# Transformer block with grouped-query and neighbourhood attention for two sequences

A Trainium2 kernel in Tile, and a series of changes to it. Each change is traced through the code, then its result is given.

The kernel runs one transformer block over a 512-token and a 1024-token sequence: modulated normalisation, projections, grouped-query attention in `gqa`, neighbourhood attention in `na`, gated merging and a feed-forward part. Most phases are Python generators that yield progress values, and `weave` always advances the generator with the smallest value, which fixes the order in which code is emitted. Where `mm3` or `mm3s` is used, float32 operands are split into `hi` and `lo` F32R parts and their products summed in PSUM by three matmuls, while ScalarE and VectorE evacuate and GpSimd takes some elementwise work. The softmax reciprocals are stored to the DRAM scratch slices `za` and `zb` and loaded back broadcast over 64 partitions into `zr`. Tile follows every tile's accesses and inserts the waits, and each tag's `bufs` bounds how many of its tiles hold slots.

## The inputs

The reference program's inputs, by name, type and shape:

~~~text
x_prompt: float32 [1, 512, 1024]
x_sample: float32 [1, 1024, 1024]
c_prompt: float32 [1, 1024]
c_sample: float32 [1, 1024]
w_ada: float32 [1, 1024, 6144]
b_ada: float32 [1, 6144]
w_in: float32 [1, 1024, 4352]
q_norm_a: float32 [1, 64]
k_norm_a: float32 [1, 64]
rpb_b: float32 [1, 8, 15, 31]
w_out_a: float32 [1, 512, 1024]
w_out_b: float32 [1, 512, 1024]
w_out: float32 [1, 1024, 1024]
ln_mix_g: float32 [1, 1024]
ln_mix_b: float32 [1, 1024]
w_ff1: float32 [1, 1024, 4096]
w_ff2: float32 [1, 4096, 1024]
ln_ff_g: float32 [1, 1024]
ln_ff_b: float32 [1, 1024]
~~~

## The kernel

This version passes the check below. Parts that the changes do not touch are left out, as marked.

~~~python
from contextlib import ExitStack
from functools import partial
import numpy as np
import concourse.bass as bass
import concourse.tile as tile
from concourse import mybir
from concourse.masks import make_identity
from concourse._compat import with_exitstack
F32 = mybir.dt.float32
F32R = mybir.dt.float32r
BF16 = mybir.dt.bfloat16
AF = mybir.ActivationFunctionType
ALU = mybir.AluOpType
AX = mybir.AxisListType
P = 128
D = 1024
KT = D // P
CH = 512
TT = CH // P
GW = 64
HD = 64
FF = 4096
ALPHA = 2.0 ** 0.25
EPS = 1e-6
KC0 = (0, 8, 24, 32)
RPB_W = 1009
NM = 26
MK = 3
LN = 0.35
AHEAD = 1
GQ = (0.55, 0.58)
AT = (1.02, 0.96)
LEAD = (0.06, 0.1)
NLEAD = (0.1, 0.16)
GAP = 8
HP = 1000
NEG = -1e30
class Kern:
    def __init__(self, ctx, tc, a):
        self.ctx, self.tc, self.nc, self.a = ctx, tc, tc.nc, a
    @staticmethod
    def weave(*gens):
        live = [[0.0, i, g] for i, g in enumerate(gens)]
        while live:
            e = min(live)
            try:
                e[0] = next(e[2]) or 0.0
            except StopIteration:
                live.remove(e)
    @staticmethod
    def share(g, total):
        for i, _ in enumerate(g):
            yield (i + 1.0) / total
    @staticmethod
    def coarse(g):
        for x in g:
            if x is not None:
                yield x
    def in_order(self, *gens):
        with self.tc.manual_schedule(engines={mybir.EngineType.PE}):
            self.weave(*gens)
    @staticmethod
    def primed(g):
        first = next(g)
        def rest():
            yield first
            yield from g
        return rest()
    @staticmethod
    def chain(*parts):
        total, done = float(sum(w for _, w in parts)), 0.0
        for g, w in parts:
            for x in g:
                yield (done + w * x) / total
            done += w
    def pool(self, name, side="left", bufs=1, **kw):
        st = ExitStack()
        p = st.enter_context(self.tc.tile_pool(name=name, bufs=bufs, side=side, reuse_waits="tile", **kw))
        return p, st
    def wunit(self, src, pool=None, tag="", bufs=4, gain=None, raws=None, engine=None):
        nc = self.nc
        if raws:
            raw = raws.tile([P, D], F32, tag="raw", name="raw", bufs=6)
        else:
            raw = self.W.tile([P, D], F32, tag="wraw", name="wraw", bufs=3)
        nc.sync.dma_start(raw, src)
        if gain is not None:
            nc.gpsimd.tensor_tensor(raw, raw, gain, op=ALU.mult)
        hi = (pool or self.W).tile([P, D], F32R, tag="whi" + tag, name="whi", bufs=bufs)
        lo = (pool or self.W).tile([P, D], F32R, tag="wlo" + tag, name="wlo", bufs=bufs)
        nc.scalar.activation(hi, raw, AF.Copy)
        (engine or nc.vector).tensor_tensor(lo, raw, hi, op=ALU.subtract)
        return hi, lo
    def stream(self, srcs, ahead=AHEAD, **kw):
        srcs, units = list(srcs), []
        for i in range(len(srcs)):
            while len(units) < min(i + 1 + ahead, len(srcs)):
                units.append(self.wunit(srcs[len(units)], **kw))
            yield units[i]
    def load_twice(self, dst, src):
        for h in range(2):
            self.nc.sync.dma_start(dst[h * 64:(h + 1) * 64].bitcast(F32), src)
    def mm3(self, out, l, r, start, stop):
        mm = self.nc.tensor.matmul
        mm(out, l[0], r[0], start=start, stop=False)
        mm(out, l[0], r[1], start=False, stop=False)
        mm(out, l[1], r[0], start=False, stop=stop)
    def mm3s(self, out, l, r, start, stop):
        mm = self.nc.tensor.matmul
        for i, (x, y) in enumerate(((l[0], r[0]), (l[0], r[1]), (l[1], r[0]))):
            mm(out, x, y, start=start and i == 0, stop=stop and i == 2)
            if self.small:
                self.small.pop(0)()
            yield
    def drain(self):
        while self.small:
            self.small.pop(0)()
    def dps(self):
        self.nd += 1
        return self.psD[self.nd % len(self.psD)].tile([P, CH], F32, tag="D", name="D")
    def rstd(self, pool, out, var, scale, n):
        for _ in self.rstd_steps(pool, out, var, scale, n):
            pass
    def rstd_steps(self, pool, out, var, scale, n):
        nc = self.nc
        ve = pool.tile([P, n], F32, tag="rs_v", name="rs_v", bufs=4)
        t = pool.tile([P, n], F32, tag="rs_t", name="rs_t", bufs=4)
        nc.vector.tensor_scalar(ve, var, scale, EPS, op0=ALU.mult, op1=ALU.add)
        nc.gpsimd.tensor_tensor(out, ve, self.mhalf[:, :n], op=ALU.pow)
        yield
        self.tc.keep_in_program_order(nc.vector.tensor_tensor(t, out, out, op=ALU.mult))
        nc.vector.tensor_tensor(t, t, ve, op=ALU.mult)
        nc.vector.tensor_scalar(t, t, -0.5, 1.5, op0=ALU.mult, op1=ALU.add)
        nc.vector.tensor_tensor(out, out, t, op=ALU.mult)
    def ln_row(self, pool, mv, xt):
        nc = self.nc
        st = pool.tile([P, 2, 6], F32, tag="bn_st", name="bn_st", bufs=4)
        for h in range(2):
            nc.vector.bn_stats(st[:, h, :], xt[:, h * 512:(h + 1) * 512])
        nc.vector.bn_aggr(mv, st)
    def ln_steps(self, pool, xts, tag, out, n=TT):
        mv = pool.tile([P, n, 2], F32, tag="mv" + tag, name="mv", bufs=2)
        rs = pool.tile([P, n], F32, tag="rs" + tag, name="rs", bufs=2)
        out.extend((mv, rs))
        for i in range(n):
            self.ln_row(pool, mv[:, i, :], xts[i])
            if i == n - 1:
                self.rstd(pool, rs, mv[:, :, 1], 1.0, n)
            yield
    def ln_stats(self, pool, xts, tag):
        out = []
        for _ in self.ln_steps(pool, xts, tag, out, len(xts)):
            pass
        return out
    def mod_tile(self, *args, **kw):
        for x in self.mod_steps(*args, **kw):
            pass
        return x
    def mod_steps(self, pool, xns, s, sh0, sc0, kt, vector=False):
# ... lines 160 to 165 left out
        u = pool.tile([P, CH], F32, tag="uf", name="uf", bufs=3)
# ... lines 167 to 172 left out
    def setup(self):
# ... lines 174 to 176 left out
        C = self.C
        self.W, W_st = self.pool("wts")
        self.ctx.enter_context(W_st)
        self.dr = self.ctx.enter_context(tc.tile_pool(name="dr", bufs=1, space=bass.MemoryType.DRAM))
        self.ident = C.tile([P, P], F32, name="ident")
        make_identity(nc, self.ident)
        self.mhalf = C.tile([P, 40], F32, name="mhalf")
        nc.vector.memset(self.mhalf, -0.5)
        self.modc = C.tile([P, 2, 48], F32, name="modc")
        self.bcol = C.tile([P, 48], F32, name="bcol")
    def mod_pool(self):
        self.cpool, self.csb_st = self.pool("csb")
        self.csb = self.cpool.tile([P, 2, D], F32, name="csb")
    def mod_first(self, pool, xns, upool, U):
        nc, a = self.nc, self.a
        ct = pool.tile([P, KT, 2], F32, name="ct")
        sg = pool.tile([P, KT, 2], F32, name="sg")
        cs = pool.tile([P, KT, 4], F32R, name="cs")
# ... lines 195 to 203 left out
        def sums(b):
            ps = self.dps()
            for h in range(2):
                for i, w in enumerate(unit(2 * b + h)):
                    for k in range(4):
                        nc.tensor.matmul(ps[0:4, 0:256], cs[:, h * 4 + k, :], w[:, k * 256:(k + 1) * 256],
                                         start=h == 0 and i == 0 and k == 0, stop=h == 1 and i == 1 and k == 3)
            return ps
        ahead = sums(0)
        yield
        for b in range(KT):
# ... lines 215 to 217 left out
            row = pool.tile([4, 256], F32, tag="mrow", name="mrow", bufs=2)
# ... lines 219 to 229 left out
        for s in range(2):
            cb = pool.tile([P, D], F32, tag="cb", name="cb", bufs=1)
# ... lines 232 to 234 left out
    def mod_column(self, nt, w, pool):
        for s in range(2):
            junk = pool.tile([P, D], BF16, tag="junk", name="junk", bufs=1)
            self.nc.vector.tensor_tensor_reduce(junk, w, self.csb[:, s, :], 1.0, 0.0, ALU.mult, ALU.add,
                                                accum_out=self.modc[:, s, nt:nt + 1])
    def mod_rest(self, n0, n1):
        for nt in range(n0, n1):
            w = self.W.tile([P, D], F32, tag="wraw", name="wraw", bufs=3)
            self.nc.sync.dma_start(w, self.a["wada"][nt - 16])
            self.mod_column(nt, w, self.cpool)
            yield (nt + 1.0 - n0) / (n1 - n0)
    def mod_finish(self, pool):
# ... lines 247 to 253 left out
        for s in range(2):
            for gi, c0 in ((0, 16), (1, 40)):
                ps = self.dps()
                nc.tensor.transpose(ps[0:8, 0:P], self.modc[:, s, c0:c0 + 8], self.ident)
                g = pool.tile([8, P], F32, tag="grow", name="grow", bufs=2)
                nc.vector.tensor_copy(g, ps[0:8, 0:P])
                d = self.dr.tile([D], F32, name=f"grow_{s}_{gi}")
                nc.sync.dma_start(d.rearrange("(n p) -> n p", p=P), g)
                self.grow[s, gi] = d
    def u_load(self, ch, pool, t):
        seq, t0 = ch
        xt = pool.tile([P, D], F32, tag="xt", name="xt", bufs=8)
        self.nc.sync.dma_start(xt, self.x[seq][t0 + t * P:t0 + (t + 1) * P, :])
        return xt
    def u_norm(self, xts, pool):
        ln = []
        for _ in self.ln_steps(pool, xts, "u", ln):
            yield
        mv, rs = ln
        for t in range(TT):
            self.nc.vector.tensor_scalar(xts[t], xts[t], mv[:, t, 0:1], rs[:, t:t + 1], op0=ALU.subtract, op1=ALU.mult)
            yield
    def u_tile(self, *args):
        for _ in self.u_steps(*args):
            pass
    def u_steps(self, seq, xns, pool, upool, U, kt):
        nc = self.nc
        for u in self.mod_steps(pool, xns, seq, 0, 8, kt, seq == 0):
            if u is None:
                yield
        uh = upool.tile([P, CH], F32R, tag="uh", name="uh")
        ul = upool.tile([P, CH], F32R, tag="ul", name="ul")
        nc.scalar.activation(uh, u, AF.Copy)
        nc.vector.tensor_tensor(ul, u, uh, op=ALU.subtract)
        U.append((uh, ul))
        yield
    def tokmajor(self, U, ws, kper, n, ps):
        ps.extend(self.dps() for _ in range(TT))
        nu = KT // kper
# ... lines 293 to 303 left out
    def wstats(self, hi_lo, U, out):
        hi, lo = hi_lo
        ps = self.dps()
        for k in range(KT):
            yield from self.mm3s(ps, (hi[:, k * P:(k + 1) * P], lo[:, k * P:(k + 1) * P]), U[k], k == 0, k == KT - 1)
        out.append(ps)
    def wstat(self, hi_lo, Us):
        hi, lo = hi_lo
        ps = [self.dps() for _ in Us]
        for c, U in enumerate(Us):
            for k in range(KT):
                self.mm3(ps[c], (hi[:, k * P:(k + 1) * P], lo[:, k * P:(k + 1) * P]), U[k], k == 0, k == KT - 1)
        return ps
    def stack(self, pool, src, dsts, scale=None, perm=False):
        nc = self.nc
        for j in range(2):
            t = pool.tile([P, CH], F32R, tag="stk", name="stk", bufs=5)
# ... lines 321 to 333 left out
    def rope_norm(self, pool, rq, rk):
        nc = self.nc
        rs, steps = [], []
        for xs, nh in ((rq, 8), (rk, 2)):
            n = TT * nh
            ss = pool.tile([P, n], F32, tag=f"ss{nh}", name="ss", bufs=1)
            rs.append(pool.tile([P, n], F32, tag=f"rsr{nh}", name="rsr", bufs=1))
            for t in range(TT):
                q = pool.tile([P, 512], F32, tag="rt", name="rt", bufs=2)[:, :nh * HD]
# ... lines 343 to 352 left out
    def rope(self, pool, rq, nh, rs, cg, sg):
# ... lines 354 to 357 left out
        t2 = pool.tile([P, 512], F32, tag="rt", name="rt", bufs=2)[:, :n]
# ... lines 359 to 361 left out
        q2 = pool.tile([P, n], F32, tag=f"q2_{nh}", name="q2", bufs=4)
# ... lines 363 to 367 left out
    def rope_tables(self, pool, t0):
        nc, a = self.nc, self.a
        cs = pool.tile([P, 2, TT, HD], F32, tag="rcs", name="rcs", bufs=1)
# ... lines 371 to 373 left out
        for nm in ("q_norm", "k_norm"):
            g = pool.tile([P, 2, HD], F32, tag="g" + nm, name="g", bufs=1)
# ... lines 376 to 381 left out
            t = pool.tile([P, 2, TT, HD], F32, tag="t" + nm, name="rtab", bufs=1)
# ... lines 383 to 386 left out
    def pair_stack(self, pool, q2s, hp, dsts):
        got = []
        def turn(t):
            if t == 0:
                got.append(self.dps())
            self.nc.tensor.transpose(got[0][:, t * P:(t + 1) * P], q2s[t][:, hp * P:(hp + 1) * P], self.ident)
            if t == TT - 1:
                self.stack(pool, got[0], dsts)
        self.small.extend(partial(turn, t) for t in range(TT))
    def proj(self, ch, U, pool):
# ... lines 397 to 400 left out
        ws = self.stream([a["wvb"][i] for i in range(4)] + [a["wq"][i] for i in range(4)]
                         + [a["wkv"][i] for i in range(2)] + [a["wst"][i] for i in range(8)])
        tq, tk = self.rope_tables(pool, t0)
        done = 0
        ps = []
        for x in self.tokmajor(U, ws, 2, 512, ps):
            done += x is not None
            yield x if x is None else done / 18.0
        for t in range(TT):
            v = pool.tile([P, CH], F32, tag="rq", name="vb", bufs=4)
            nc.scalar.activation(v, ps[t], AF.Copy)
            r = t0 // GW + 2 * t
            for hp in range(4):
                for i in range(2):
                    c0 = (r % 4 + i) * GW
                    nc.sync.dma_start(s["vb"][hp][c0:c0 + GW, r // 4], v[i * GW:(i + 1) * GW, hp * P:(hp + 1) * P])
        ps = []
        for x in self.tokmajor(U, ws, 2, 512, ps):
            done += x is not None
            yield x if x is None else done / 18.0
        rq = []
        for t in range(TT):
            r = pool.tile([P, 512], F32, tag="rq", name="rq", bufs=4)
# ... lines 424 to 428 left out
        ps = []
        for x in self.tokmajor(U, ws, 4, 256, ps):
            done += x is not None
            yield x if x is None else done / 18.0
        for t in range(TT):
            r = pool.tile([P, P], F32, tag="rk", name="rk", bufs=4)
            nc.scalar.activation(r, ps[t][:, 0:128], AF.Copy)
            rk.append(r)
            vh = pool.tile([P, 2, 2, HD], F32R, tag="vhl", name="vhl", bufs=2)
            pv = ps[t][:, 128:256].rearrange("p (k d) -> p k d", d=HD)
            nc.scalar.activation(vh[:, :, 0, :], pv, AF.Copy)
            nc.vector.tensor_tensor(vh[:, :, 1, :], pv, vh[:, :, 0, :], op=ALU.subtract)
            r = t0 + t * P
            nc.sync.dma_start(s["va"][r:r + P, :], vh.bitcast(F32).rearrange("p a b d -> p (a b d)"))
        next(norm)
        q2, k2 = [], []
        def q_rope(t):
            q2.append(self.rope(pool, rq[t], 8, rs[0][:, t * 8:t * 8 + 8], tq[:, 0, t], tq[:, 1, t]))
        def k_rope(t):
            k2.append(self.rope(pool, rk[t], 2, rs[1][:, t * 2:t * 2 + 2], tk[:, 0, t], tk[:, 1, t]))
        def q_stack(hp):
            self.pair_stack(pool, q2, hp, [s["qa"][2 * hp + j][:, sl] for j in range(2)])
        def k_stack(_):
            self.pair_stack(pool, k2, 0, [s["ka"][j][:, sl] for j in range(2)])
# ... lines 453 to 455 left out
        for i in range(8):
            ps = []
            yield from self.wstats(next(ws), U, ps)
            ps = ps[0]
            if i < 4:
# ... lines 461 to 470 left out
    def gates(self, chs, Us, pool, func):
        nc, a = self.nc, self.a
        for i, w in enumerate(self.stream(a["wst"][8 + i] for i in range(16))):
            for (seq, t0), U in zip(chs, Us):
                ps = []
                yield from self.wstats(w, U, ps)
                g = pool.tile([P, CH], F32, tag="gst", name="gst", bufs=2)
                nc.scalar.activation(g, ps[0], func)
                nc.gpsimd.dma_start(self.scr[seq]["g"][i][:, t0:t0 + CH], g)
                for _ in range(GAP if len(self.psD) == 1 else 0):
                    yield
            yield (i + 1) / 16.0
    def gqa(self, seq, pool, psp):
        nc = self.nc
        T = self.T[seq]
        s = self.scr[seq]
        nh, nk = T // CH, T // P
        blocks = [(kv, h, qc) for kv in range(2) for h in range(4 * kv, 4 * kv + 4) for qc in range(nh)]
        KV, Qs = {}, {}
        LAG, DEPTH = (1, 2) if nh > 1 else (1, 1)
        def load(kv, h):
            if kv is not None and kv not in KV:
                K = []
                for r in range(2):
                    k = pool.tile([P, T], F32R, tag=f"K{r}", name="K", bufs=2)
                    o = 64 * (r if kv == 0 else 1 - r)
                    self.load_twice(k, s["ka"][kv][o:o + 64, :])
                    K.append(k)
                V = pool.tile([P, nk, P], F32R, tag="V", name="V", bufs=2)
                nc.sync.dma_start(V.bitcast(F32), s["va"][:, kv * P:(kv + 1) * P].rearrange("(k p) d -> p k d", p=P))
                KV[kv] = (K, V)
            if h not in Qs:
                Q = pool.tile([P, T], F32R, tag="Q", name="Q", bufs=2)
                nc.sync.dma_start(Q.bitcast(F32), s["qa"][h])
                Qs[h] = Q
        def scores(blk, qt):
            kv, h, qc = blk
            K, Q = KV[kv][0], Qs[h]
            got = []
            q = Q[:, qc * CH + qt * P:qc * CH + (qt + 1) * P]
            def product(k, r):
                if not got:
                    got.append(psp.tile([P, T], F32, tag="ST" if nh == 1 else "S", name="S", bufs=3 if nh == 1 else 2))
                nc.tensor.matmul(got[0][:, k * CH:(k + 1) * CH], q, K[r][:, k * CH:(k + 1) * CH],
                                 start=r == 0, stop=r == 1)
            def softmax():
                S = got[0]
                m = pool.tile([P, 1], F32, tag="m", name="m", bufs=4)
                nc.vector.tensor_reduce(m, S[:, :T], axis=AX.X, op=ALU.max, negate=True)
                p = pool.tile([P, T], F32, tag="P", name="P", bufs=8 + LAG)
                if qt == 0:
                    Z[blk] = pool.tile([P, TT], F32, tag="z", name="z", bufs=3)
                z = Z[blk]
                nc.scalar.activation(p, S[:, :T], AF.Exp, bias=m, scale=1.0, accum_out=z[:, qt:qt + 1])
                if qt == TT - 1:
                    nc.vector.reciprocal(z, z)
                Ps[blk].append(p)
            return [partial(product, k, r) for k in range(nh) for r in range(2)], softmax
        def turns(blk, k):
            got = []
            def turn(qt):
                if not got:
                    got.append(psp.tile([P, CH], F32, tag="ST" if nh == 1 else "T", name="T", bufs=3 if nh == 1 else 2))
                nc.tensor.transpose(got[0][:, qt * P:(qt + 1) * P], Ps[blk][qt][:, k * P:(k + 1) * P], self.ident)
            def split():
                tp = got[0]
                ph = pool.tile([P, CH], F32R, tag="ph", name="ph", bufs=2 + DEPTH + (nh > 1))
                pl = pool.tile([P, CH], F32R, tag="pl", name="pl", bufs=2 + DEPTH + (nh > 1))
                nc.scalar.activation(ph, tp, AF.Copy)
                nc.vector.tensor_tensor(pl, tp, ph, op=ALU.subtract)
                pend.append((blk, k, ph, pl))
            return [partial(turn, qt) for qt in range(TT)], split
        def products():
            blk, k, ph, pl = pend.pop(0)
            V = KV[blk[0]][1]
            def product(i, p):
                if k == 0 and i == 0:
                    acc[blk] = psp.tile([P, CH], F32, tag="A", name="A", bufs=1)
                nc.tensor.matmul(acc[blk], V[:, k, :], p, start=k == 0 and i == 0, stop=k == nk - 1 and i == 1)
            return [partial(product, 0, ph), partial(product, 1, pl)], (blk if k == nk - 1 else None)
        def finish(blk):
            kv, h, qc = blk
            a = acc.pop(blk)
            t = pool.tile([64, CH], F32, tag="ot", name="ot", bufs=1)
            nc.scalar.activation(t, a[64:128], AF.Copy)
            o = pool.tile([64, CH], F32, tag="o", name="o", bufs=1)
            nc.vector.tensor_tensor(o, a[0:64], t, op=ALU.add)
            nc.gpsimd.tensor_tensor(o, o, zr.pop(blk), op=ALU.mult)
            nc.gpsimd.dma_start(s["oa"][h * 64:(h + 1) * 64, qc * CH:(qc + 1) * CH], o)
        def norms(blk):
            kv, h, qc = blk
            zr[blk] = pool.tile([64, CH], F32, tag="zr", name="zr", bufs=1)
            nc.gpsimd.dma_start(zr[blk], s["za"][h][qc * CH:(qc + 1) * CH].partition_broadcast(64))
        Ps, acc, pend, Z, zr = {b: [] for b in blocks}, {}, [], {}, {}
        load(*blocks[0][:2])
        lead = LEAD[seq]
        yield lead
        kq = nk // TT
        first = [(b, qt) for b in blocks for qt in range(TT)]
        second = [None] * (TT + LAG) + [(b, k) for b in blocks for k in range(nk)]
        second[:TT + LAG] = [None] * (kq * (TT + LAG))
        steps = len(second) // kq + 1
        for i in range(steps):
            bigs, softmax = [], None
            if i % TT == 1 and 1 < i <= len(first) + 1:
                kv, h, qc = blk = first[i - 2][0]
                nc.scalar.dma_start(s["za"][h][qc * CH:(qc + 1) * CH].rearrange("(t p) -> p t", p=P), Z.pop(blk))
            if i < len(first):
                blk, qt = first[i]
                if qt == 1:
                    n = i // TT
                    if n + 1 < len(blocks):
                        load(blocks[n + 1][0], blocks[n + 1][1])
                    if n + nh < len(blocks):
                        load(None, blocks[n + nh][1])
                bigs, softmax = scores(blk, qt)
            for j in range(kq):
                small, split = [], None
                if kq * i + j < len(second) and second[kq * i + j]:
                    small, split = turns(*second[kq * i + j])
                    if second[kq * i + j][1] == nk // 2:
                        norms(second[kq * i + j][0])
                big, end = bigs[j * 2:j * 2 + 2], None
                hold = DEPTH + (pend[0][1] == 0) if pend else 0
                n = len(pend) - DEPTH + 1 if small else 2
                while pend and n > 0 and (len(pend) >= hold or not small):
                    b, e = products()
                    big, end, n = big + b, end or e, n - 1
                for n in range(max(len(small), len(big))):
                    for x in (small, big):
                        if n < len(x):
                            x[n]()
                    yield lead + (1.0 - lead) * (i + (j + (n + 1.0) / TT) / kq) / (steps + 1)
# ... lines 604 to 611 left out
        while pend:
            big, end = products()
            for x in big:
                x()
                yield 1.0
            if end:
                finish(end)
    def na(self, seq, pool, psp):
        nc, a = self.nc, self.a
        T = self.T[seq]
        s = self.scr[seq]
        rows = T // GW
        nrt = rows // 8
        KR = 12 if nrt > 1 else 8
        ng, NK = KR // 4, KR * 32
        mask = pool.tile([P, nrt * 4, NK], BF16, name="mask")
        nc.gpsimd.dma_start(mask, a["mask%d" % seq])
        heads, vals = {}, {}
        def load(h):
            if h in heads:
                return heads[h]
            if h % 2 == 0:
                V = pool.tile([P, 4, rows // 4, P], F32, tag="V", name="V", bufs=2)
                src = s["vb"][h // 2]
                for i in range(4):
                    vr = V[i * 32:(i + 1) * 32]
                    for b in range(4):
                        c0 = i * GW + KC0[b]
                        nc.sync.dma_start(vr[:, b], src[c0:c0 + 32])
                vals[h // 2] = V
            Q = pool.tile([P, T], F32R, tag="Q", name="Q", bufs=2)
            nc.sync.dma_start(Q.bitcast(F32), s["qb"][h])
            K = []
            for r in range(2):
                k = pool.tile([P, T], F32R, tag=f"K{r}", name="K", bufs=2)
                o = 64 * (r if h % 2 == 0 else 1 - r)
                self.load_twice(k, s["kb"][h][o:o + 64, :])
                K.append(k.rearrange("p (r c) -> p r c", c=GW))
            heads[h] = (Q, K)
            return heads[h]
        def load_bias(h):
            W = pool.tile([P, RPB_W], F32, tag="Wb", name="Wb", bufs=3)
            rp = a["rpb"]
            nc.sync.dma_start(W, bass.AP(tensor=rp.tensor, offset=h * 23 * 64, ap=[[64, 8], [1, 16], [1, RPB_W]]))
            tables[h] = W
        tables, biases = {}, {}
        def bias(h, rt, b):
            W = tables[h]
            ro = 4 * rt - 8 * rt + 7
            f0 = 1471 - 64 * (ro + 4) - (KC0[b] - 16 * b + 15) - 16
            wm = pool.tile([P, NK], F32, tag="wm", name="wm", bufs=4)
            wv = bass.AP(tensor=W.tensor, offset=W.offset + f0, ap=[list(W.ap[0]), [-64, KR], [-1, 32]])
            nc.gpsimd.tensor_tensor(wm.rearrange("p (r c) -> p r c", c=32), wv,
                                    mask[:, rt * 4 + b, :].rearrange("p (r c) -> p r c", c=32), op=ALU.add)
            biases[h, rt, b] = wm
        def scores(h, rt, b):
            Q, K = load(h)
            kr0 = 4 * rt
            wm = biases.pop((h, rt, b))
            got = []
            q = Q[:, rt * CH + b * P:rt * CH + (b + 1) * P]
            def product(r):
                if not got:
                    got.append(psp.tile([P, NK], F32, tag="S" if nrt > 1 else "ST", name="S", bufs=2 if nrt > 1 else 3))
                nc.tensor.matmul(got[0], q, K[r][:, kr0:kr0 + KR, KC0[b]:KC0[b] + 32], start=r == 0, stop=r == 1)
            def softmax():
                sb = pool.tile([P, NK], F32, tag="sb", name="sb", bufs=2)
                m = pool.tile([P, 1], F32, tag="m", name="m", bufs=4)
                nc.vector.tensor_tensor_reduce(sb, got[0], wm, 1.0, -3e38, ALU.add, ALU.max, accum_out=m)
                nc.vector.tensor_scalar(m, m, -1.0, None, op0=ALU.mult)
                p = pool.tile([P, NK], F32, tag="P", name="P", bufs=4)
                if b == 0:
                    Z[h, rt] = pool.tile([P, 4], F32, tag="z", name="z", bufs=3)
                z = Z[h, rt]
                nc.scalar.activation(p, sb, AF.Exp, bias=m, scale=1.0, accum_out=z[:, b:b + 1])
                if b == 3:
                    nc.vector.reciprocal(z, z)
                return p
            return [partial(product, r) for r in range(2)], softmax
        def turns(p):
            got = []
            def turn(g):
                if not got:
                    got.append(psp.tile([P, NK], F32, tag="T" if nrt > 1 else "ST", name="T", bufs=2 if nrt > 1 else 3))
                nc.tensor.transpose(got[0][:, g * P:(g + 1) * P], p[:, g * P:(g + 1) * P], self.ident)
            def copy():
                pt = pool.tile([P, NK], F32, tag="pt", name="pt", bufs=3)
                nc.scalar.activation(pt, got[0], AF.Copy)
                return pt
            return [partial(turn, g) for g in range(ng)], copy
        def weigh(h, rt, b, pt, g):
            if b == 0 and g == 0:
                acc[h, rt] = psp.tile([P, CH], F32, tag="A", name="A", bufs=2 if nrt > 1 else 1)
            nc.tensor.matmul(acc[h, rt][0:64, b * P:(b + 1) * P],
                             vals[h // 2][:, b, rt + g, (h % 2) * 64:(h % 2) * 64 + 64],
                             pt[:, g * P:(g + 1) * P], start=g == 0, stop=g == ng - 1)
        def finish(h, rt, acc):
            o = pool.tile([64, CH], F32, tag="o", name="o", bufs=2)
            v = lambda x: x.rearrange("p (b r c) -> p b r c", b=4, c=16)
            v2 = lambda x: x.rearrange("p (r b c) -> p b r c", b=4, c=16)
            ov, zv = v2(o), v(zr.pop((h, rt)))
            if nrt > 1:
                nc.vector.tensor_tensor(ov, v(acc[0:64]), zv, op=ALU.mult)
            else:
                nc.vector.tensor_copy(ov, v(acc[0:64]))
                nc.gpsimd.tensor_tensor(ov, ov, zv, op=ALU.mult)
            nc.gpsimd.dma_start(s["ob"][h * 64:(h + 1) * 64, rt * CH:(rt + 1) * CH], o)
        items = [(h, rt, b) for h in range(8) for rt in range(nrt) for b in range(4)]
        def norms(h, rt):
            zr[h, rt] = pool.tile([64, CH], F32, tag="zr", name="zr", bufs=1)
            nc.gpsimd.dma_start(zr[h, rt], s["zb"][h][rt * CH:(rt + 1) * CH].partition_broadcast(64))
        acc, ps, pts, Z, zr = {}, [], [], {}, {}
        load_bias(0)
        load(0)
        load_bias(1)
        for it in items[:3]:
            bias(*it)
        lead = NLEAD[seq]
        yield lead
        n = len(items)
        for i in range(n + 3):
            if i + 3 < n:
                bias(*items[i + 3])
            if i + 4 * nrt < n and i % (4 * nrt) == 0:
                load(items[i + 4 * nrt][0])
            if i + 8 * nrt < n and i % (4 * nrt) == 0:
                load_bias(items[i + 8 * nrt][0])
            if i >= 1 and i - 1 < n and items[i - 1][2] == 3:
                h, rt = items[i - 1][:2]
                nc.scalar.dma_start(s["zb"][h][rt * CH:(rt + 1) * CH].rearrange("(b p) -> p b", p=P), Z.pop((h, rt)))
            big, softmax = scores(*items[i]) if i < n else ([], None)
            small, copy = turns(ps.pop(0)) if 2 <= i < n + 2 else ([], None)
            if i >= 3:
                it, pt = items[i - 3], pts.pop(0)
                big = big + [partial(weigh, *it, pt, g) for g in range(ng)]
            for j in range(max(len(big), len(small))):
                for x in (big, small):
                    if j < len(x):
                        x[j]()
                with self.tc.high_priority(HP):
                    if softmax and j == 1:
                        ps.append(softmax())
                    if copy and j == ng - 1:
                        pts.append(copy())
                yield lead + (1.0 - lead) * (i + (j + 1.0) / (2 + ng)) / (n + 3)
            if i >= 2 and i < n + 2 and items[i - 2][2] == 3:
                norms(*items[i - 2][:2])
            if i >= 3 and it[2] == 3:
                finish(it[0], it[1], acc.pop(it[:2]))
    def affine(self, x, mu, rs, g, b):
        nc = self.nc
        nc.vector.scalar_tensor_tensor(x, x, mu, g, op0=ALU.subtract, op1=ALU.mult)
        nc.vector.scalar_tensor_tensor(x, x, rs, b, op0=ALU.mult, op1=ALU.add)
    def out_merge(self, ch, pool, M):
        nc, a = self.nc, self.a
        seq, t0 = ch
        sl = slice(t0, t0 + CH)
        s = self.scr[seq]
        O = []
        for nm in ("oa", "ob"):
            for k in range(4):
                raw = self.W.tile([P, CH], F32, tag="wraw", name="wraw", bufs=3)
                nc.sync.dma_start(raw, s[nm][k * P:(k + 1) * P, sl])
                oh = pool.tile([P, CH], F32R, tag="oh", name="oh", bufs=8)
                ol = pool.tile([P, CH], F32R, tag="ol", name="ol", bufs=8)
# ... lines 777 to 779 left out
        ws = self.primed(self.stream(a["wab"][n] for n in range(KT)))
        yield 0.0
        for n, (hi, lo) in enumerate(ws):
            ts = []
            for j in range(2):
# ... lines 785 to 789 left out
                g = pool.tile([P, CH], F32, tag="og", name="og", bufs=4)
                nc.sync.dma_start(g, s["g"][8 * j + n][:, sl])
                if seq:
                    nc.scalar.activation(g, g, AF.Sigmoid)
                nc.vector.tensor_tensor(g, ps, g, op=ALU.mult)
                ts.append(g)
            nc.gpsimd.tensor_tensor(ts[0], ts[0], ts[1], op=ALU.add)
            mh = pool.tile([P, CH], F32R, tag="mh", name="mh", bufs=8)
            ml = pool.tile([P, CH], F32R, tag="ml", name="ml", bufs=8)
            nc.scalar.activation(mh, ts[0], AF.Copy)
            nc.vector.tensor_tensor(ml, ts[0], mh, op=ALU.subtract)
            M.append((mh, ml))
            yield (n + 1.0) / KT
    def out_mix(self, ch, M, R, pool, cst):
        nc, a = self.nc, self.a
        seq, t0 = ch
        g1 = cst.tile([P, D], F32, tag="g1", name="g1")
        nc.sync.dma_start(g1, self.grow[seq, 0].partition_broadcast(P))
        ws = self.primed(self.stream(a["wo"][i] for i in range(8)))
        yield
        R.extend(pool.tile([P, D], F32, tag="r", name="r", bufs=4) for _ in range(TT))
        for hf in range(2):
            hs = slice(hf * CH, (hf + 1) * CH)
            ps = [self.dps() for _ in range(TT)]
            for j in range(4):
                hi, lo = next(ws)
                for t in range(TT):
                    for i in range(2):
                        k = 2 * j + i
                        mh, ml = M[k]
                        self.mm3(ps[t], (mh[:, t * P:(t + 1) * P], ml[:, t * P:(t + 1) * P]),
                                 (hi[:, i * CH:(i + 1) * CH], lo[:, i * CH:(i + 1) * CH]), k == 0, k == KT - 1)
                yield
            for t in range(TT):
                x = pool.tile([P, CH], F32, tag="ox", name="ox", bufs=2)
                nc.sync.dma_start(x, self.x[seq][t0 + t * P:t0 + (t + 1) * P, hs])
                nc.vector.tensor_tensor(R[t][:, hs], ps[t], g1[:, hs], op=ALU.mult)
                nc.vector.scalar_tensor_tensor(R[t][:, hs], x, ALPHA, R[t][:, hs], op0=ALU.mult, op1=ALU.add)
    def out_norm(self, ch, R, pool):
        nc = self.nc
        seq, t0 = ch
        s = self.scr[seq]
        sl = slice(t0, t0 + CH)
        ln = []
        for i, _ in enumerate(self.ln_steps(pool, R, "o", ln)):
            yield 0.05 * (i + 1)
        mv, rs = ln
        for t in range(TT):
            self.affine(R[t], mv[:, t, 0:1], rs[:, t:t + 1], self.lnmg, self.lnmb)
            nc.sync.dma_start(s["x1"][t0 + t * P:t0 + (t + 1) * P, :], R[t])
            yield 0.2 + 0.1 * (t + 1)
        ln = []
# ... lines 842 to 844 left out
        for t in range(TT):
            nc.vector.tensor_scalar(R[t], R[t], mv[:, t, 0:1], rs[:, t:t + 1], op0=ALU.subtract, op1=ALU.mult)
            yield 0.8 + 0.05 * (t + 1)
        for kt in range(KT):
            nc.sync.dma_start(s["u2"][kt][:, sl], self.mod_tile(pool, R, seq, 24, 32, kt))
            yield 1.0 + 0.01 * (kt + 1)
    def ff_load(self, ch, upool, tag):
        nc = self.nc
        seq, t0 = ch
        U = []
        for k in range(KT):
            raw = self.W.tile([P, CH], F32, tag="wraw", name="wraw", bufs=3)
            nc.sync.dma_start(raw, self.scr[seq]["u2"][k][:, t0:t0 + CH])
            uh = upool.tile([P, CH], F32R, tag="uh" + tag, name="uh", bufs=8)
            ul = upool.tile([P, CH], F32R, tag="ul" + tag, name="ul", bufs=8)
# ... lines 860 to 863 left out
    def ff(self, chs, Us, ws, pool, ypool, cst):
        nc, a = self.nc, self.a
        G = 4
        Y = None
        ng = FF // P // G
        steps, done = float(ng * (G + 1) * len(chs)), 0
        for gi in range(ng):
            last = gi == ng - 1
            g2 = None
            if last:
                g2 = self.ff_consts(cst(), chs[0][0])
                for c, (seq, t0) in enumerate(chs):
                    for t in range(TT):
                        y = Y[c][t]
                        x1 = self.W.tile([P, D], F32, tag="wraw", name="wraw", bufs=3)
# ... lines 879 to 882 left out
            for cs in ([[c] for c in range(len(chs))] if last else [range(len(chs))]):
                H = []
                for f in range(G):
# ... lines 886 to 889 left out
                    for c, p in zip(cs, ps):
                        h = pool.tile([P, CH], F32, tag="h", name="h", bufs=2)
                        nc.scalar.activation(h, p, AF.Relu)
                        nc.vector.tensor_tensor(h, h, p, op=ALU.mult)
                        hh = pool.tile([P, CH], F32R, tag="hh", name="hh", bufs=8)
                        hl = pool.tile([P, CH], F32R, tag="hl", name="hl", bufs=8)
# ... lines 896 to 901 left out
                if Y is None:
                    Y = [[ypool.tile([P, D], F32, tag="y", name="y", bufs=8) for _ in range(TT)] for _ in chs]
# ... lines 904 to 927 left out
    def ff_consts(self, cst, seq):
        nc, a = self.nc, self.a
        g2 = cst.tile([P, D], F32, tag="g2", name="g2")
        nc.sync.dma_start(g2, self.grow[seq, 1].partition_broadcast(P))
        if seq == 0:
            self.lnfg = cst.tile([P, D], F32, name="lnfg")
            self.lnfb = cst.tile([P, D], F32, name="lnfb")
            nc.sync.dma_start(self.lnfg, a["lnfg"].partition_broadcast(P))
            nc.sync.dma_start(self.lnfb, a["lnfb"].partition_broadcast(P))
        return g2
    def ff_store(self, cst, ch, t, y, mv, rs, tail=False):
# ... lines 939 to 941 left out
        nm = cst.tile([P, 1], F32, tag="nmf", name="nm", bufs=3)
# ... lines 943 to 952 left out
    def scratch(self):
        self.scr = []
        for q in range(2):
            T = self.T[q]
            t = lambda nm, sh: self.dr.tile(sh, F32, name=f"{nm}{q}")
# ... lines 958 to 963 left out
    def run(self):
# ... lines 965 to 972 left out
        def psum(name, **kw):
            st = ExitStack()
            return st.enter_context(tc.tile_pool(name=name, space=bass.MemoryType.PSUM, reuse_waits="tile", **kw)), st
# ... lines 976 to 994 left out
        UP = []
# ... lines 996 to 999 left out
        XP, XS = [self.u_load(pc, xp, t) for t in range(TT)], [[], []]
# ... lines 1001 to 1009 left out
        mp_st.close()
        def lead():
            yield 0.5
            XS[0].extend(self.u_load(scs[0], xp, t) for t in range(TT))
            yield 0.78
            for i, _ in enumerate(self.u_norm(XS[0], xp)):
                yield 0.8 + 0.02 * i
        def sample_u():
            norm = self.u_norm(XS[1], xp)
            for kt in range(KT):
                if kt < TT:
                    XS[1].append(self.u_load(scs[1], xp, kt))
                next(norm)
                yield from self.u_steps(1, XS[0], tmp, upS, US[0], kt)
            for kt in range(KT):
                yield from self.u_steps(1, XS[1], tmp, upS, US[1], kt)
# ... lines 1026 to 1028 left out
        US = [[], []]
# ... lines 1030 to 1042 left out
        def finish():
            self.mod_finish(tmp)
            yield 1.0
# ... lines 1046 to 1072 left out
        self.lnmg = cst.tile([P, D], F32, name="lnmg")
        self.lnmb = cst.tile([P, D], F32, name="lnmb")
# ... lines 1075 to 1077 left out
        R = []
        mix = self.out_mix(pc, M, R, tmp, cst)
        next(mix)
        for i, c in enumerate(chs):
# ... lines 1082 to 1087 left out
            R = []
            if ahead:
                mix = self.out_mix(chs[i + 1], M, R, tmp, cst)
                def merge():
                    for x in ahead:
                        yield x
                        if x == 0.5:
                            next(mix)
                self.weave(merge(), norm)
            if i == 1:
                UF = self.ff_load(pc, upF, "p")
# ... lines 1099 to 1102 left out
        def consts():
            return late["pool"]
# ... lines 1105 to 1107 left out
        def last_norm():
            for x in norm:
                yield LN * x
            cst_st.close()
            st.close()
            late["pool"], late["st"] = self.pool("fc")
            late["u"], late["ust"] = self.pool("fu")
        self.weave(last_norm(), ffp)
        US = [self.ff_load(scs[0], late["u"], "s"), self.ff_load(scs[1], upF, "p")]
# ... lines 1117 to 1120 left out
def kernel_body(ctx: ExitStack, tc: tile.TileContext, a):
    Kern(ctx, tc, a).run()
def _rope_tables():
    t = np.arange(1024)
    inv = 1.0 / (10000.0 ** (np.arange(16) * 2.0 / 32))
    ang = np.concatenate([(t // GW)[:, None] * inv[None], (t % GW)[:, None] * inv[None]], -1)
    cos = np.repeat(np.cos(ang), 2, axis=1)
    sin = np.repeat(np.sin(ang), 2, axis=1)
    sin[:, 0::2] *= -1.0
    return cos.astype(np.float32), sin.astype(np.float32)
def _mask(rows):
    nrt = rows // 8
    KR = 12 if nrt > 1 else 8
# ... lines 1134 to 1146 left out
    def kp(w, kper):
        n = w.shape[1]
        return ca(w.reshape(KT // kper, kper, P, n).transpose(0, 2, 1, 3).reshape(KT // kper, P, kper * n))
    def st(w):
        k, n = w.shape
        return ca(w.reshape(k // P, P, n // P, P).transpose(2, 1, 0, 3).reshape(n // P, P, k))
# ... lines 1153 to 1174 left out
_OUTS = {"y_prompt": (512, 1024), "y_sample": (1024, 1024)}
def kernel(**inputs):
# ... lines 1177 to 1180 left out
    a = {n: nc.dram_tensor("in_" + n, x.shape, mybir.dt.from_np(x.dtype), kind="ExternalInput").ap()
         for n, x in arrays.items()}
    for n, shape in _OUTS.items():
        a[n] = nc.dram_tensor("out_" + n, shape, F32, kind="ExternalOutput").ap()
# ... lines 1185 to 1190 left out
~~~

## The check

Each version is built for the chip and then run in the instruction-level simulator with its race detector on. The run must end, and the outputs must be finite and agree with the reference within bounds. A version can fail by a data race (a PSUM bank conflict among them), a semaphore race, a deadlock, NaN or inf, wrong values, a read of memory that it has not written, or a refusal by the build. The simulator fills memory that was never written with NaN and refuses most reads of bytes that still belong to an earlier tile. Tile gives a tile its slot at its first write; tiles of one tag take their slots in the order in which the code first writes them, while other ready work may be reordered; a deadlock over slots is found when the kernel is built.

## Change 1, to the kernel above

~~~diff
--- before.py
+++ after.py
@@ -30,8 +30,8 @@
 AHEAD = 1
 GQ = (0.55, 0.58)
 AT = (1.02, 0.96)
-LEAD = (0.06, 0.1)
-NLEAD = (0.1, 0.16)
+LEAD = (0.06, 0.12)
+NLEAD = (0.14, 0.16)
 GAP = 8
 HP = 1000
 NEG = -1e30
@@ -708,18 +708,13 @@
         def finish(h, rt, acc):
             o = pool.tile([64, CH], F32, tag="o", name="o", bufs=2)
             v = lambda x: x.rearrange("p (b r c) -> p b r c", b=4, c=16)
-            v2 = lambda x: x.rearrange("p (r b c) -> p b r c", b=4, c=16)
-            ov, zv = v2(o), v(zr.pop((h, rt)))
-            if nrt > 1:
-                nc.vector.tensor_tensor(ov, v(acc[0:64]), zv, op=ALU.mult)
-            else:
-                nc.vector.tensor_copy(ov, v(acc[0:64]))
-                nc.gpsimd.tensor_tensor(ov, ov, zv, op=ALU.mult)
-            nc.gpsimd.dma_start(s["ob"][h * 64:(h + 1) * 64, rt * CH:(rt + 1) * CH], o)
+            nc.vector.tensor_tensor(o.rearrange("p (r b c) -> p b r c", b=4, c=16), v(acc[0:64]), v(zr.pop((h, rt))),
+                                    op=ALU.mult)
+            nc.sync.dma_start(s["ob"][h * 64:(h + 1) * 64, rt * CH:(rt + 1) * CH], o)
         items = [(h, rt, b) for h in range(8) for rt in range(nrt) for b in range(4)]
         def norms(h, rt):
             zr[h, rt] = pool.tile([64, CH], F32, tag="zr", name="zr", bufs=1)
-            nc.gpsimd.dma_start(zr[h, rt], s["zb"][h][rt * CH:(rt + 1) * CH].partition_broadcast(64))
+            nc.sync.dma_start(zr[h, rt], s["zb"][h][rt * CH:(rt + 1) * CH].partition_broadcast(64))
         acc, ps, pts, Z, zr = {}, [], [], {}, {}
         load_bias(0)
         load(0)
@@ -741,9 +736,6 @@
                 nc.scalar.dma_start(s["zb"][h][rt * CH:(rt + 1) * CH].rearrange("(b p) -> p b", p=P), Z.pop((h, rt)))
             big, softmax = scores(*items[i]) if i < n else ([], None)
             small, copy = turns(ps.pop(0)) if 2 <= i < n + 2 else ([], None)
-            if i >= 3:
-                it, pt = items[i - 3], pts.pop(0)
-                big = big + [partial(weigh, *it, pt, g) for g in range(ng)]
             for j in range(max(len(big), len(small))):
                 for x in (big, small):
                     if j < len(x):
@@ -753,7 +745,12 @@
                         ps.append(softmax())
                     if copy and j == ng - 1:
                         pts.append(copy())
-                yield lead + (1.0 - lead) * (i + (j + 1.0) / (2 + ng)) / (n + 3)
+                yield lead + (1.0 - lead) * (i + (j + 1.0) / (1 + ng)) / (n + 3)
+            if i >= 3:
+                it, pt = items[i - 3], pts.pop(0)
+                for g in range(ng):
+                    weigh(*it, pt, g)
+                yield lead + (1.0 - lead) * (i + 1.0) / (n + 3)
             if i >= 2 and i < n + 2 and items[i - 2][2] == 3:
                 norms(*items[i - 2][:2])
             if i >= 3 and it[2] == 3:
@@ -767,6 +764,7 @@
         seq, t0 = ch
         sl = slice(t0, t0 + CH)
         s = self.scr[seq]
+        ws = self.primed(self.stream(a["wab"][n] for n in range(KT)))
         O = []
         for nm in ("oa", "ob"):
             for k in range(4):
@@ -777,7 +775,6 @@
                 nc.scalar.activation(oh, raw, AF.Copy)
                 nc.vector.tensor_tensor(ol, raw, oh, op=ALU.subtract)
                 O.append((oh, ol))
-        ws = self.primed(self.stream(a["wab"][n] for n in range(KT)))
         yield 0.0
         for n, (hi, lo) in enumerate(ws):
             ts = []
~~~

The change retunes `LEAD` and `NLEAD`, makes `finish` in `na` one VectorE multiply, moves the `ob` store and the `zr` load to `nc.sync`, issues `weigh` after the inner loop, and primes `out_merge`'s `ws` before the `oa`/`ob` loads. Two things are to be checked: whether `acc` and `zr` slots free without a circular wait, and whether the primed units leave `wraw`, `whi` and `wlo` slots obtainable in code order.

Number the items of one `(h, rt)` group 4g to 4g+3. Step i weighs item i-3, so `acc` is first written at step 4g+3 and read by `finish` at step 4g+6; the next `acc` starts at step 4g+7, which suits the single `A` slot at `nrt` 1. The multiply also needs `zr`, loaded at step 4g+5 from the `zb` slice stored at step 4g+4, after the `reciprocal` of item 4g+3. Every matmul behind that chain is emitted by step 4g+6, and the next `zr` load comes at step 4g+9. All these waits point backward, so no circle forms. `acc` is the only PSUM input of the multiply.

With `AHEAD = 1`, `primed` makes two units, which take two of the four `whi` and `wlo` slots; the eight `raw` loads take none, so the move leaves the order of `whi` and `wlo` first writes as it was. No `yield` separates the units from the loads, so no other generator writes between them. Each `wraw` tile is read only by the copy and subtract emitted just after its load, and its slot returns without a later matmul.

Verdict: it passes the check.

Result: the version passed the check.

## Change 2, on top of change 1

~~~diff
--- before.py
+++ after.py
@@ -30,8 +30,8 @@
 AHEAD = 1
 GQ = (0.55, 0.58)
 AT = (1.02, 0.96)
-LEAD = (0.06, 0.12)
-NLEAD = (0.14, 0.16)
+LEAD = 0.05
+NLEAD = 0.11
 GAP = 8
 HP = 1000
 NEG = -1e30
@@ -476,7 +476,7 @@
                 yield from self.wstats(w, U, ps)
                 g = pool.tile([P, CH], F32, tag="gst", name="gst", bufs=2)
                 nc.scalar.activation(g, ps[0], func)
-                nc.gpsimd.dma_start(self.scr[seq]["g"][i][:, t0:t0 + CH], g)
+                nc.sync.dma_start(self.scr[seq]["g"][i][:, t0:t0 + CH], g)
                 for _ in range(GAP if len(self.psD) == 1 else 0):
                     yield
             yield (i + 1) / 16.0
@@ -524,6 +524,7 @@
                 nc.scalar.activation(p, S[:, :T], AF.Exp, bias=m, scale=1.0, accum_out=z[:, qt:qt + 1])
                 if qt == TT - 1:
                     nc.vector.reciprocal(z, z)
+                    nc.sync.dma_start(s["za"][h][qc * CH:(qc + 1) * CH].rearrange("(t p) -> p t", p=P), Z.pop(blk))
                 Ps[blk].append(p)
             return [partial(product, k, r) for k in range(nh) for r in range(2)], softmax
         def turns(blk, k):
@@ -556,15 +557,14 @@
             o = pool.tile([64, CH], F32, tag="o", name="o", bufs=1)
             nc.vector.tensor_tensor(o, a[0:64], t, op=ALU.add)
             nc.gpsimd.tensor_tensor(o, o, zr.pop(blk), op=ALU.mult)
-            nc.gpsimd.dma_start(s["oa"][h * 64:(h + 1) * 64, qc * CH:(qc + 1) * CH], o)
+            nc.sync.dma_start(s["oa"][h * 64:(h + 1) * 64, qc * CH:(qc + 1) * CH], o)
         def norms(blk):
             kv, h, qc = blk
             zr[blk] = pool.tile([64, CH], F32, tag="zr", name="zr", bufs=1)
-            nc.gpsimd.dma_start(zr[blk], s["za"][h][qc * CH:(qc + 1) * CH].partition_broadcast(64))
+            nc.sync.dma_start(zr[blk], s["za"][h][qc * CH:(qc + 1) * CH].partition_broadcast(64))
         Ps, acc, pend, Z, zr = {b: [] for b in blocks}, {}, [], {}, {}
         load(*blocks[0][:2])
-        lead = LEAD[seq]
-        yield lead
+        yield LEAD
         kq = nk // TT
         first = [(b, qt) for b in blocks for qt in range(TT)]
         second = [None] * (TT + LAG) + [(b, k) for b in blocks for k in range(nk)]
@@ -572,9 +572,6 @@
         steps = len(second) // kq + 1
         for i in range(steps):
             bigs, softmax = [], None
-            if i % TT == 1 and 1 < i <= len(first) + 1:
-                kv, h, qc = blk = first[i - 2][0]
-                nc.scalar.dma_start(s["za"][h][qc * CH:(qc + 1) * CH].rearrange("(t p) -> p t", p=P), Z.pop(blk))
             if i < len(first):
                 blk, qt = first[i]
                 if qt == 1:
@@ -600,7 +597,7 @@
                     for x in (small, big):
                         if n < len(x):
                             x[n]()
-                    yield lead + (1.0 - lead) * (i + (j + (n + 1.0) / TT) / kq) / (steps + 1)
+                    yield LEAD + (1.0 - LEAD) * (i + (j + (n + 1.0) / TT) / kq) / (steps + 1)
                 with self.tc.high_priority(HP):
                     if split:
                         split()
@@ -686,6 +683,7 @@
                 nc.scalar.activation(p, sb, AF.Exp, bias=m, scale=1.0, accum_out=z[:, b:b + 1])
                 if b == 3:
                     nc.vector.reciprocal(z, z)
+                    nc.sync.dma_start(s["zb"][h][rt * CH:(rt + 1) * CH].rearrange("(b p) -> p b", p=P), Z.pop((h, rt)))
                 return p
             return [partial(product, r) for r in range(2)], softmax
         def turns(p):
@@ -721,8 +719,7 @@
         load_bias(1)
         for it in items[:3]:
             bias(*it)
-        lead = NLEAD[seq]
-        yield lead
+        yield NLEAD
         n = len(items)
         for i in range(n + 3):
             if i + 3 < n:
@@ -731,11 +728,11 @@
                 load(items[i + 4 * nrt][0])
             if i + 8 * nrt < n and i % (4 * nrt) == 0:
                 load_bias(items[i + 8 * nrt][0])
-            if i >= 1 and i - 1 < n and items[i - 1][2] == 3:
-                h, rt = items[i - 1][:2]
-                nc.scalar.dma_start(s["zb"][h][rt * CH:(rt + 1) * CH].rearrange("(b p) -> p b", p=P), Z.pop((h, rt)))
             big, softmax = scores(*items[i]) if i < n else ([], None)
             small, copy = turns(ps.pop(0)) if 2 <= i < n + 2 else ([], None)
+            if i >= 3:
+                it, pt = items[i - 3], pts.pop(0)
+                big = big + [partial(weigh, *it, pt, g) for g in range(ng)]
             for j in range(max(len(big), len(small))):
                 for x in (big, small):
                     if j < len(x):
@@ -745,12 +742,7 @@
                         ps.append(softmax())
                     if copy and j == ng - 1:
                         pts.append(copy())
-                yield lead + (1.0 - lead) * (i + (j + 1.0) / (1 + ng)) / (n + 3)
-            if i >= 3:
-                it, pt = items[i - 3], pts.pop(0)
-                for g in range(ng):
-                    weigh(*it, pt, g)
-                yield lead + (1.0 - lead) * (i + 1.0) / (n + 3)
+                yield NLEAD + (1.0 - NLEAD) * (i + (j + 1.0) / (2 + ng)) / (n + 3)
             if i >= 2 and i < n + 2 and items[i - 2][2] == 3:
                 norms(*items[i - 2][:2])
             if i >= 3 and it[2] == 3:
@@ -764,7 +756,6 @@
         seq, t0 = ch
         sl = slice(t0, t0 + CH)
         s = self.scr[seq]
-        ws = self.primed(self.stream(a["wab"][n] for n in range(KT)))
         O = []
         for nm in ("oa", "ob"):
             for k in range(4):
@@ -775,6 +766,7 @@
                 nc.scalar.activation(oh, raw, AF.Copy)
                 nc.vector.tensor_tensor(ol, raw, oh, op=ALU.subtract)
                 O.append((oh, ol))
+        ws = self.primed(self.stream(a["wab"][n] for n in range(KT)))
         yield 0.0
         for n, (hi, lo) in enumerate(ws):
             ts = []
~~~

The change makes `LEAD` and `NLEAD` scalars, moves several DMAs to `nc.sync`, stores `z` inside `softmax`, returns `weigh` to the inner loop and primes `ws` after the `O` loads. Two things are to be checked: whether every `za` and `zb` store follows the `reciprocal` and precedes the `norms` read, and whether `pts.pop(0)` yields the item that `weigh` names.

In `gqa`, the softmax with `qt == TT - 1` emits `nc.vector.reciprocal(z, z)`, then the `za` store of the same `z`, then `Ps[blk].append(p)`. `norms` runs at `k == nk // 2`, which is 2 or 4. The transposes for `k` 0 came earlier, and their `turn(3)` indexes `Ps[blk][3]`, the entry appended after the store. So every block's store precedes its load in code. In `na`, the store sits in the softmax of item 4g+3 at step 4g+3, and `norms` runs at step 4g+5. Sharing `nc.sync` would not order store and load, as the Trainium skill's DMA page says; the tracked read-after-write on the scratch slice makes the load wait for the store's completion.

`copy` appends item i-2 to `pts` at `j == ng - 1` of step i, for steps 2 to n+1. When step i pops, i-2 entries have been appended and i-3 popped, leaving exactly item i-3, which is `items[i - 3]`. Its `ng` weighs finish inside the loop, before `finish`.

Verdict: it passes the check.

Result: the version passed the check.

## Change 3, to the kernel above

~~~diff
--- before.py
+++ after.py
@@ -572,7 +572,7 @@
         steps = len(second) // kq + 1
         for i in range(steps):
             bigs, softmax = [], None
-            if i % TT == 1 and 1 < i <= len(first) + 1:
+            if i % TT == 1 and 1 < i <= len(first):
                 kv, h, qc = blk = first[i - 2][0]
                 nc.scalar.dma_start(s["za"][h][qc * CH:(qc + 1) * CH].rearrange("(t p) -> p t", p=P), Z.pop(blk))
             if i < len(first):
~~~

The change lowers by one the upper bound on `i` in the condition under which `gqa` stores a block's `z` to `za`. Two things are to be checked: whether each block in `blocks`, the last included, still meets an `i` that stores its `z`, and whether every `za` slice that `norms` broadcasts into `zr` has been written before that read.

The store fires at `i % TT == 1` and takes `first[i - 2][0]`. Block number b fills entries 4b to 4b+3 of `first`, so its store falls at i = 4b+5. For the 512-token sequence `nh` is 1, `blocks` has 8 entries and `len(first)` is 32. Blocks 0 to 6 store at i = 5 to 29. Block 7, which is `(1, 7, 0)`, needs i = 33, and 33 fails `i <= len(first)`. The loop does reach that step, since `steps` is 38, but no other printed line stores this `z`.

`norms` runs at `k == nk // 2` = 2. `second` begins with five `None` entries, so block b meets `norms` at i = 5 + 4b + 2 = 4b+7, two steps after its store. Blocks 0 to 6 are therefore ordered. For block 7, i = 35 broadcasts `s["za"][7][0:512]` into all 64 partitions of `zr`, and nothing has ever written that slice. The load returns the NaN fill, 64 × 512 elements of it.

Verdict: it produces NaN or inf.

Result: the version produced NaN or inf.

~~~text
NonfiniteError: za7_0_126 has 32768 nan elements, 100%
~~~

## Change 4, to the kernel above

~~~diff
--- before.py
+++ after.py
@@ -30,8 +30,8 @@
 AHEAD = 1
 GQ = (0.55, 0.58)
 AT = (1.02, 0.96)
-LEAD = (0.06, 0.1)
-NLEAD = (0.1, 0.16)
+LEAD = (0.06, 0.12)
+NLEAD = (0.14, 0.16)
 GAP = 8
 HP = 1000
 NEG = -1e30
@@ -741,9 +741,6 @@
                 nc.scalar.dma_start(s["zb"][h][rt * CH:(rt + 1) * CH].rearrange("(b p) -> p b", p=P), Z.pop((h, rt)))
             big, softmax = scores(*items[i]) if i < n else ([], None)
             small, copy = turns(ps.pop(0)) if 2 <= i < n + 2 else ([], None)
-            if i >= 3:
-                it, pt = items[i - 3], pts.pop(0)
-                big = big + [partial(weigh, *it, pt, g) for g in range(ng)]
             for j in range(max(len(big), len(small))):
                 for x in (big, small):
                     if j < len(x):
@@ -753,7 +750,12 @@
                         ps.append(softmax())
                     if copy and j == ng - 1:
                         pts.append(copy())
-                yield lead + (1.0 - lead) * (i + (j + 1.0) / (2 + ng)) / (n + 3)
+                yield lead + (1.0 - lead) * (i + (j + 1.0) / (1 + ng)) / (n + 3)
+            if i >= 3:
+                it, pt = items[i - 3], pts.pop(0)
+                for g in range(ng):
+                    weigh(*it, pt, g)
+                yield lead + (1.0 - lead) * (i + 1.0) / (n + 3)
             if i >= 2 and i < n + 2 and items[i - 2][2] == 3:
                 norms(*items[i - 2][:2])
             if i >= 3 and it[2] == 3:
@@ -767,6 +769,7 @@
         seq, t0 = ch
         sl = slice(t0, t0 + CH)
         s = self.scr[seq]
+        ws = self.primed(self.stream(a["wab"][n] for n in range(KT)))
         O = []
         for nm in ("oa", "ob"):
             for k in range(4):
@@ -777,7 +780,6 @@
                 nc.scalar.activation(oh, raw, AF.Copy)
                 nc.vector.tensor_tensor(ol, raw, oh, op=ALU.subtract)
                 O.append((oh, ol))
-        ws = self.primed(self.stream(a["wab"][n] for n in range(KT)))
         yield 0.0
         for n, (hi, lo) in enumerate(ws):
             ts = []
~~~

The change retunes `LEAD` and `NLEAD`, issues `na`'s `weigh` matmuls after the inner loop, and primes `out_merge`'s `ws` before the `oa`/`ob` loads. Two things are to be checked: whether `wraw`, `whi` and `wlo` slots can be granted in the new first-write order without a circular wait, and whether `weigh` gets its own item's `pt` and completes each `acc` before `finish`.

`primed` calls `next` once, and with `AHEAD = 1` the stream builds two units: two `wraw` tiles, two `whi`, two `wlo`. The eight `oa`/`ob` loads follow, each taking a `wraw` tile and one of eight `oh` and `ol` slots, and no `whi` or `wlo`. No `yield` lies between, so no other generator's first write intervenes, and the sequence of `whi` and `wlo` first writes is unaltered by moving the loads. Each of the ten `wraw` tiles is read by a ScalarE copy and a VectorE subtract emitted directly after its load. Its slot, one of three, is freed by instructions that stand before every later request in the code, so no circle closes.

At step i the loop appends item i-2 to `pts` behind item i-3, and `pts.pop(0)` then takes item i-3, matching `items[i - 3]`. Two of three `pt` slots are live. Items 4g to 4g+3 fill the four 128-column quarters of `acc` at steps 4g+3 to 4g+6. Each `start` clears bits, not data, so finished quarters survive, and `finish` stands after the fourth.

Verdict: it passes the check.

Result: the version passed the check.
